# A change to a kernel

A Trainium2 kernel in raw Bass. Each change is traced through the code before it is run; then its result is given, and at the end why.

## The inputs

From the reference program:

~~~python
D_MODEL = 1024
BATCH = 1
SEQ = 512
DEPTH = 2
DEC_BATCH = 8
DEC_SEQ = 4
PAST_LEN = 4096
PAGE_SIZE = 128
N_EVEN = (DEPTH + 1) // 2
N_ODD = DEPTH // 2
N_VMIX = max(N_ODD - 1, 0)
MIX_A = D_MODEL // 2
H_A = 4
DV_A = MIX_A // H_A
DK_A = DV_A // 2
KA_DIM = H_A * DK_A
GK_RANK = 16
GK_NORM = 16.0
MIX_B = D_MODEL - MIX_A
H_B = 4
DV_B = MIX_B // H_B
N_B = 128
KB_DIM = H_B * N_B
SPLIT_SIZES = (KA_DIM, KA_DIM, MIX_A, MIX_A, GK_RANK, KB_DIM, KB_DIM, MIX_B, MIX_B)
IN_EVEN = sum(SPLIT_SIZES)
CHUNK = 64
LB_FLOOR = 1e-20
N_C = 64
H_C = D_MODEL // N_C
D_DECAY_LORA = 64
D_AAA_LORA = 64
D_MV_LORA = 32
D_GATE_LORA = 128
FFN_DIM = -(-8 * D_MODEL // (3 * 256)) * 256
PLE_DIM = 256
RMS_EPS = 1e-6
GN_EPS = 64e-5
kernel_name = 'gla_hgrn2_rwkv7_hybrid_step'
~~~

The reference program's inputs, by name, type and shape:

~~~text
x_prompt: float32 [1, 512, 1024]
x_sample: float32 [8, 4, 1024]
p_prompt: float32 [2, 1, 512, 256]
p_sample: float32 [2, 8, 4, 256]
state_gla: float32 [1, 8, 4, 64, 128]
state_hgrn: float32 [1, 8, 4, 128, 128]
state_rwkv: float32 [1, 8, 16, 64, 64]
state_shift: float32 [1, 8, 1024]
norm_mix: float32 [2, 1024]
norm_ffn: float32 [2, 1024]
norm_ple: float32 [2, 1024]
norm_final: float32 [1024]
w_in_even: float32 [1, 1024, 3600]
w_gk2: float32 [1, 16, 256]
b_gk: float32 [1, 256]
gla_norm: float32 [1, 128]
hgrn_gamma: float32 [1, 512]
hgrn_norm: float32 [1, 128]
w_out_even: float32 [1, 1024, 1024]
rw_mu: float32 [1, 6, 1024]
rw_wr: float32 [1, 1024, 1024]
rw_wk: float32 [1, 1024, 1024]
rw_wv: float32 [1, 1024, 1024]
rw_wo: float32 [1, 1024, 1024]
rw_w0: float32 [1, 1024]
rw_w1: float32 [1, 1024, 64]
rw_w2: float32 [1, 64, 1024]
rw_a0: float32 [1, 1024]
rw_a1: float32 [1, 1024, 64]
rw_a2: float32 [1, 64, 1024]
rw_v0: float32 [0, 1024]
rw_v1: float32 [0, 1024, 32]
rw_v2: float32 [0, 32, 1024]
rw_g1: float32 [1, 1024, 128]
rw_g2: float32 [1, 128, 1024]
rw_kk: float32 [1, 1024]
rw_ka: float32 [1, 1024]
rw_rk: float32 [1, 16, 64]
rw_lnw: float32 [1, 1024]
rw_lnb: float32 [1, 1024]
w_ffn_gate: float32 [2, 1024, 2816]
w_ffn_up: float32 [2, 1024, 2816]
w_ffn_down: float32 [2, 2816, 1024]
w_ple: float32 [2, 256, 1024]
w_ple_gate: float32 [2, 1024, 1024]
~~~

## The kernel

This version passes the check below. Parts that the changes do not touch are left out, as marked.

~~~python
from contextlib import ExitStack
import numpy as np
import concourse.bass as bass
from concourse import mybir
F32 = mybir.dt.float32
F32R = mybir.dt.float32r
ACT = mybir.ActivationFunctionType
ALU = mybir.AluOpType
ds = bass.ds
P = 128
D = 1024
KT = D // P
TP = 512
NB, ST = 8, 4
TS = NB * ST
# ... lines 16 to 37 left out
    def done(self, step):
        self.n += 1
        assert (self.name, step) not in self.seen, (self.name, step)
        self.seen[self.name, step] = self.n
        return self.sem, 1
# ... lines 43 to 46 left out
    def at(self, step):
        if self.known is not None:
            return self.sem, self.known[self.name, step]
        return self.sem, 1
VEC0 = [("norm_mix", 16), ("norm_ffn", 16), ("norm_ple", 16), ("norm_final", 8), ("b_gk", 2), ("gla_norm", 1),
        ("hgrn_gamma", 4), ("hgrn_norm", 1), ("rw_mu", 48), ("rw_w0", 8), ("rw_a0", 8)]
VEC1 = [("rw_kk", 8), ("rw_ka", 8), ("rw_rk", 8), ("rw_lnw", 8), ("rw_lnb", 8), ("state_shift", 64)]
# ... lines 54 to 59 left out
def even_tables():
# ... lines 61 to 66 left out
    return np.concatenate(masks + [scan_resets(CE), p % TS // ST == np.arange(NB)[None, :],
# ... lines 68 to 72 left out
def odd_tables():
# ... lines 74 to 79 left out
    batch = [s // ST == np.arange(NB)[None, :]]
# ... lines 81 to 106 left out
def trunk(nc, a, o, known, seen, stop=99):
    ctx = ExitStack()
    with ctx:
# ... lines 110 to 121 left out
        xs = sb("x_split", [P, 2 * KT * T], F32R)
# ... lines 123 to 135 left out
        MIXC = 30016
        mix_byte = (nc.sbuf_base + 31) // 32 * 32
        mix = sb("mix", [P, MIXC])
        ps = ctx.enter_context(nc.psum_tensor("ps", [P, 8, 512], F32))
        def col(name, i=0):
            half, at, _ = VCOL[name]
            return vec[:, half, at + i:at + i + 1]
# ... lines 143 to 185 left out
        stage("rw_o", 4, [(W("rw_wo", 0), 0, 256, 0, KT, X), (W("rw_wo", 0), 128, 256, 0, KT, X)])
# ... lines 187 to 203 left out
        def sp_stage(sp, name, between=None):
# ... lines 205 to 216 left out
            else:
                for i in range(n):
                    load(i)
                    if between is not None and i == 0:
                        between(sp)
# ... lines 222 to 242 left out
        def unit_products(pe, name, i, s, ready=None, freed=False, between=None):
            _, _, _, _, kt, (uh, ul) = stages[name][1][s]
            use = used[name][s] + i
            pe.wait_ge(head_ok[s], use + 1)
            pe.wait_ge(rest_ok[s], use + 1)
            pe.wait_ge(bank_free[s], use)
            for k in range(kt):
                if ready is not None:
                    ready(pe, k)
                for w, x, first in ((wh, uh, True), (wh, ul, False), (wl, uh, False)):
                    for h, half in enumerate(token_halves(name)):
                        mm = pe.matmul(ps[:, 2 * s + h, 0:half.stop - half.start], w[:, s, k * P:(k + 1) * P],
                                       x[:, k, half], start=first and k == 0, stop=k == kt - 1 and w is wl)
                if freed and k < kt - 1:
                    mm.then_inc(x_free, 1)
                if between is not None and k == kt // 2:
                    between()
            mm.then_inc(mm_ok[s], 1)
        def pe_stage(pe, name, ready=None, freed=False, between=None):
            n, units = stages[name]
            def products(i, last):
                for s in range(len(units)):
                    unit_products(pe, name, i, s, freed=freed and last and s == len(units) - 1)
            first = 0
            if ready is not None:
                for s in range(len(units)):
                    unit_products(pe, name, 0, s, ready if s == 0 else None, freed and n == 1,
                                  between if s == 0 else None)
# ... lines 271 to 276 left out
        def cols(at, *shape):
            n = int(np.prod(shape))
            ap = mix[:, at:at + n]
# ... lines 280 to 310 left out
        sst = [alias[:, 768:1792], alias[:, 1792:2816]] + [cols(34 * T + 5 * D + i * NB * DV, NB * DV) for i in range(3)]
        sst.append(cols(30 * T, NB * DV))
        sst = [ap.rearrange("p (b v) -> p b v", b=NB) for ap in sst]
        vx = alias[:, 2816:4864].rearrange("p (a b v) -> p a b v", a=2, b=NB)
# ... lines 315 to 321 left out
        batE = tab[:, 7 * CE + T:7 * CE + T + NB]
        same_step = tab[:, 7 * CE + T + NB:7 * CE + T + NB + TS]
# ... lines 324 to 338 left out
        def sp_vectors(sp):
            sp.dma_start(ones[:, :], a["ident"][:, P:2 * P]).then_inc(*E0.dma.loaded("o"))
            sp.dma_start(tab[:, 0:7 * CE + T + NB + TS], a["even_tables"]).then_inc(*E0.dma.loaded("t"))
            for half, table in enumerate((VEC0, VEC1)):
                at = 0
                for name, n in table:
# ... lines 345 to 348 left out
                    elif len(shape) == 2:
                        flat = flat.rearrange("i (r c) -> (i r) c", c=P)
                    elif name == "rw_rk":
                        flat = flat.rearrange("i (r e) c -> (i r) (e c)", e=2)
                    elif len(shape) == 3:
# ... lines 354 to 463 left out
        class Norm:
            def __init__(self, name, gain, before, number=None, at=MIXC - 4 * T, out=None):
                self.s, self.gain, self.before, self.number, self.out = Section(f"norm_{name}"), gain, before, number, out
                self.sq, self.sum, self.rs = cols(at, 2, T), cols(at + 2 * T, T), cols(at + 3 * T, T)
# ... lines 468 to 476 left out
        def add_squares(dve, n, s, t):
            dve.wait_ge(sq_ok, t + (n.squares + 1))
            dve.wait_ge(sum_ok, t + (n.sums + 1))
            dve.tensor_tensor(n.sum, n.sum, n.sq[:, s, :], ALU.add).then_inc(sum_ok, 1)
        def act_norm(act, n):
# ... lines 482 to 489 left out
            act.activation(two(n.rs), ps[:, 4:6, 0:TH], ACT.Ln, bias=eps_rms, scale=1.0 / D).then_inc(*s.act.done("ln"))
            act.wait_ge(*s.act.at("ln"))
            act.activation(n.rs, n.rs, ACT.Exp, scale=-0.5).then_inc(*s.act.done("rstd"))
# ... lines 493 to 498 left out
        def scaled(eng, signal, n, k):
            if n.out is not None:
                eng.scalar_tensor_tensor(out=n.out[:, k, :], in0=hT[:, k, :], scalar=n.gain(k), in1=n.rs, op0=ALU.mult,
# ... lines 502 to 505 left out
            eng.tensor_tensor(n.y[:, k % 3, :], hT[:, k, :], n.rs, ALU.mult).then_inc(*signal.done(f"y{k}"))
        def dve_norm(dve, n):
            s = n.s
            for k in range(KT if n.number is None else 0):
# ... lines 510 to 512 left out
                else:
                    dve.wait_ge(*s.dve.at(f"sum{k - 1}"))
                    dve.tensor_tensor(n.sum, n.sum, n.sq[:, k % 2, :], ALU.add).then_inc(*s.dve.done(f"sum{k}"))
# ... lines 516 to 562 left out
        def act_rstd(act, n):
            act.wait_ge(*n.s.pe.at("mean"))
            act.activation(two(n.rs), ps[:, 6:8, 0:TH], ACT.Ln, bias=eps_rms, scale=1.0 / D).then_inc(*n.s.act.done("ln"))
            act.wait_ge(*n.s.act.at("ln"))
            act.activation(n.rs, n.rs, ACT.Exp, scale=-0.5).then_inc(*n.s.act.done("rstd"))
# ... lines 568 to 600 left out
        def pe_even_in(pe):
            for u, (name, i, s, last) in enumerate(even_units):
                between = (lambda: value_rows(pe, u - 1)) if u - 1 in value_tile else None
                if u > 0:
                    unit_products(pe, name, i, s, between=between)
# ... lines 606 to 624 left out
        def act_even_in(act):
            act.dma_start(wgk2[0:16, :], a["w_gk2"][0]).then_inc(*E1.dma.loaded("wgk2"))
            decay, exps = act_decay(act), act_scores(act)
            for u, (name, i, s, last) in enumerate(even_units):
# ... lines 629 to 631 left out
                elif name == "q_b":
                    act.activation(two(qq[:, 2 + 2 * i + s, :]), out2(s), ACT.Copy).then_inc(bank_free[s], 1)
                elif u in value_tile:
                    t = value_tile[u]
                    act.activation(two(vT[:, t, :]), out2(s), ACT.Copy).then_inc(*E1.act.done(f"v{t}"))
                elif name in ("g_a", "g_b"):
# ... lines 638 to 648 left out
                for _ in range(steps_after.get(u, 0)):
# ... lines 650 to 653 left out
        def dve_even_in(dve):
            decay, factor = dve_decay(dve), dve_factors(dve)
            for u, (name, i, s, last) in enumerate(even_units):
# ... lines 657 to 667 left out
                if u == 5:
                    dve.wait_ge(*E1.pe.at("gk2"))
                    for k in range(2):
                        dve.tensor_scalar(two(lg[:, k, :]), ps[:, 4 + 2 * k:6 + 2 * k, 0:TH], col("b_gk", k), None,
                                          ALU.add).then_inc(*E1.dve.done(f"z{k}"))
# ... lines 673 to 676 left out
                for _ in range(steps_after.get(u, 0)):
# ... lines 678 to 687 left out
        def dve_decay(dve):
# ... lines 689 to 698 left out
            step(dve.tensor_scalar(lb_om, lb, -1.0, 1.0, ALU.mult, ALU.add), "lbo")
# ... lines 700 to 714 left out
            for t in range(4):
                dve.tensor_scalar(lg[:, 2 + t, :], soft[:, 2 + t, :], lb_1m[:, t:t + 1], None, ALU.add).then_inc(
                    *E2.dve.done(f"l1{t}"))
            dve.wait_ge(*E2.dve.at("l13"))
            step(dve.tensor_scalar(lb_c, lb_c, -40.0 * float(np.log(2.0)), None, ALU.add), "c")
# ... lines 720 to 728 left out
            for t in range(4):
                dve.scalar_tensor_tensor(out=lg[:, 2 + t, :], in0=lg[:, 2 + t, :], scalar=lb_c[:, t:t + 1],
                                         in1=soft[:, 2 + t, :], op0=ALU.max, op1=ALU.add).then_inc(
# ... lines 732 to 744 left out
        def scan(dve, kt):
            dve.wait_ge(*E2.dve.at("gla" if kt < 2 else f"lf{kt - 2}"))
            dve.tensor_tensor_scan(lg[:, kt, :], resetE, lg[:, kt, :], 0.0, ALU.mult, ALU.add).then_inc(
# ... lines 748 to 781 left out
        def pool_scores(pool):
# ... lines 783 to 792 left out
            for kt in range(KTILES):
# ... lines 794 to 798 left out
                for lo, n, c in ((0, NCE, CE), (TP, NB, ST)):
# ... lines 800 to 818 left out
        def masked(dve, j):
# ... lines 820 to 824 left out
            for q in range(4):
# ... lines 826 to 833 left out
                if q > 0:
                    dve.wait_ge(*E3.dve.at(f"m{h}_{q}"))
                    dve.tensor_tensor(mt[:, 0, 0:nl * 256], mt[:, 0, 0:nl * 256], out, ALU.add).then_inc(
                        *E3.dve.done(f"a{h}_{q}"))
            dve.wait_ge(*E3.dve.at(f"a{h}_3"))
            dve.tensor_tensor(pT[:, h, 0:4, :], mt[:, 0, 0:256].rearrange("p (c t) -> p c t", c=4),
                              mt[:, 0, 256:512].rearrange("p (c t) -> p c t", c=4), ALU.add).then_inc(
# ... lines 841 to 845 left out
            dve.tensor_tensor(mt[0:TS, 1, 0:32], mt[0:TS, 1, 0:32], mt[0:TS, 1, 32:64], ALU.add).then_inc(
                *E3.dve.done(f"s2{h}"))
            dve.wait_ge(*E3.dve.at(f"s2{h}"))
            dve.tensor_tensor(pT[row_group(h):row_group(h) + TS, h, 4, 0:TS], mt[0:TS, 1, 0:32], mt[0:TS, 1, 64:96], ALU.add).then_inc(
                *E3.dve.done(f"ps{h}"))
        def dve_ends(dve, kt):
# ... lines 852 to 856 left out
            dve.tensor_copy(ebl[:, kt, NCE:NCE + NB], b[:, TP:T].rearrange("p (n c) -> p n c", c=ST)[:, :, ST - 1]
# ... lines 858 to 990 left out
        def pe_carried_samples(pe):
# ... lines 992 to 994 left out
            for kt in range(KTILES):
                pe.wait_ge(*loads4[kt].at(f"ss{kt}"))
                for b in range(NB):
# ... lines 998 to 1032 left out
        def act_chunks(act):
# ... lines 1034 to 1073 left out
            for first in (0, 4):
# ... lines 1075 to 1078 left out
                if first == 0:
                    act.wait_ge(*E5.act.at("ms"))
                    act.activation(rstd_s, rstd_s, ACT.Exp, scale=-0.5).then_inc(*E5.act.done("rs"))
# ... lines 1082 to 1084 left out
        def dve_chunks(dve):
            for c in range(NCE):
                for kt in range(KTILES):
# ... lines 1088 to 1095 left out
                    dve.scalar_tensor_tensor(out=state[(c + 1) % 3][:, kt, :], in0=state[c % 3][:, kt, :],
                                             scalar=ebl[:, kt, c:c + 1], in1=src, op0=ALU.mult,
                                             op1=ALU.add).then_inc(*E4.dve.done(f"s{c}_{kt}"))
                if c == 5:
                    for kt in range(KTILES):
                        dve.wait_ge(*E4.pe.at(f"si{kt}"))
                        dve.wait_ge(*loads4[kt].at(f"ss{kt}"))
                        dve.tensor_tensor(sst[kt], sst[kt], ebl[:, kt, NCE:NCE + NB].unsqueeze(2).to_broadcast([P, NB, DV]),
# ... lines 1104 to 1110 left out
        def new_sample_state(dve, kt, g):
# ... lines 1112 to 1114 left out
            dve.tensor_tensor(new, new, ps[:, kv_banks[kt, g], :], ALU.add).then_inc(
                *E4.dve.done(f"ss{kt}" if g else f"sa{kt}"))
        def dve_normed(dve, h):
            gain = col("gla_norm") if h < HA else col("hgrn_norm")
# ... lines 1119 to 1125 left out
        def dve_normed_samples(dve):
            dve.wait_ge(*E4.act.at("os"))
            dve.wait_ge(*E5.act.at("rs"))
            for lo, hi, gain in ((0, HA, col("gla_norm")), (HA, 8, col("hgrn_norm"))):
                y = oT[:, lo:hi, TP:T]
                dve.scalar_tensor_tensor(out=y, in0=y, scalar=gain, in1=rstd_s[:, lo:hi, :], op0=ALU.mult,
                                         op1=ALU.mult).then_inc(*E5.dve.done(f"ns{lo}"))
            dve.wait_ge(*E5.dve.at(f"ns{HA}"))
            dve.tensor_tensor(oT[:, :, TP:T], oT[:, :, TP:T], gate[:, :, TP:T], ALU.mult).then_inc(*E5.dve.done("ys"))
        def pool_chunks(pool):
# ... lines 1136 to 1154 left out
            for kt in range(KTILES):
                own = qm[:, kt * 256:kt * 256 + 288].rearrange("p (b x) -> p b x", x=TS + ST)[:, :, 0:ST]
                mm = pool.tensor_copy(own, qq[:, kt, TP:T].rearrange("p (b i) -> p b i", b=NB))
            mm.then_inc(*E4.pool.done("qm"))
            for i in range(2):
                pool.tensor_tensor(vx[:, i, :, :], vtok4[:, i, :].unsqueeze(1).to_broadcast([P, NB, DV]),
                                   batE.unsqueeze(2).to_broadcast([P, NB, DV]), ALU.mult).then_inc(
# ... lines 1162 to 1187 left out
        def add_stage(name, ready, norm=None, shared=False):
# ... lines 1189 to 1211 left out
            def dve_part(dve):
                if norm is not None:
                    clear_sum(dve, norm)
                def body(i, last):
                    for s in range(2):
                        dve.wait_ge(mm_ok[s], used[name][s] + i + 1)
                        h = hT[:, ds(2 * i + s, 1), :].rearrange("p one (h t) -> p (one h) t", h=2)
                        dve.tensor_tensor(h, h, out2(s), ALU.add).then_inc(bank_free[s], 1)
# ... lines 1220 to 1236 left out
        norm_f0 = Norm("ffn0", lambda k: col("norm_ffn", k), "up00", 0)
# ... lines 1238 to 1248 left out
        norm_o = Norm("mix1", lambda k: col("norm_mix", 8 + k), "rw_r", 2, out=cols(21760, KT, T))
        norm_f1 = Norm("ffn1", lambda k: col("norm_ffn", 8 + k), "up10", 3, at=21760)
        yT = cols(4 * T, KT, T)
        ytok = cols(12 * T, 5, D)
        norm_y = Norm("final", lambda k: col("norm_final", k), "final", 5, out=yT)
# ... lines 1254 to 1257 left out
        def tail_of(i):
# ... lines 1259 to 1261 left out
            norm_p = Norm(f"ple{i}", lambda k: col("norm_ple", 8 * i + k), f"ple{i}", 3 * i + 1)
# ... lines 1263 to 1301 left out
            def up(half):
                name = f"up{i}{half}"
                base = FT * (2 * i + half) + 1
                def pe_part(pe):
                    if half == 0:
                        pe_stage(pe, name, tile_ready(norm_f), between=lambda: pe_mean(pe, norm_f))
# ... lines 1308 to 1320 left out
                def dve_part(dve):
                    if half == 0:
                        dve.wait_ge(*norm_f.s.act.at("rstd"))
                    def body(j, last):
                        dve.wait_ge(mm_ok[0], used[name][0] + j + 1)
                        dve.wait_ge(prod_ok, base + j)
                        dve.tensor_tensor(two(act_out), two(norm_f.rs), out2(0), ALU.mult).then_inc(bank_free[0], 1)
# ... lines 1328 to 1330 left out
                        dve.tensor_tensor(two(prod), two(norm_f.rs), out2(1), ALU.mult).then_inc(bank_free[1], 1)
# ... lines 1332 to 1348 left out
            def pe_ple(pe):
                for j, it, s in tiles:
                    unit_products(pe, name, it, s, tile_ready(norm_p) if j == 0 else None,
                                  between=(lambda: pe_mean(pe, norm_p)) if j == 0 else None)
# ... lines 1353 to 1380 left out
            def dve_ple(dve):
                dve.wait_ge(*norm_p.s.act.at("rstd"))
                clear_sum(dve, norm_n)
                for j, it, s in tiles:
# ... lines 1385 to 1387 left out
                    dve.tensor_tensor(two(sig_out[:, s, :]), two(norm_p.rs), out2(s), ALU.mult).then_inc(bank_free[s], 1)
# ... lines 1389 to 1397 left out
                    dve.tensor_tensor(hT[:, j, :], hT[:, j, :], prod, ALU.add).then_inc(added_ok, 1)
# ... lines 1399 to 1403 left out
        rs_of = lambda tt: norm_y.rs[0:(P if tt < 4 else TS), tt:tt + 1]
# ... lines 1405 to 1416 left out
        def act_final(act):
            gained(act, KT - 1)
            act.wait_ge(*F.pe.at("mean"))
            for rows, at in ((slice(0, P), slice(0, 4)), (slice(0, TS), slice(4, 5))):
                act.activation(norm_y.rs[rows, at], ps[rows, 7, at], ACT.Ln, bias=eps[rows, 0:1],
                               scale=1.0 / D).then_inc(*F.act.done(f"ln{at.start}"))
            act.wait_ge(*F.act.at("ln4"))
            for rows, at in ((slice(0, P), slice(0, 4)), (slice(0, TS), slice(4, 5))):
                act.activation(norm_y.rs[rows, at], norm_y.rs[rows, at], ACT.Exp, scale=-0.5).then_inc(
# ... lines 1426 to 1492 left out
        O2 = Section("odd_quads")
        O3 = Section("odd_gate")
        tiles_k = mix[:, 0:8704].rearrange("p (k x) -> p k x", k=KT)
# ... lines 1496 to 1500 left out
        qrF = mix[:, 8704:17408].rearrange("p (i s t) -> p i s t", i=KT, s=2)
        by64 = lambda ap: ap.rearrange("p (n t) -> p n t", t=CP)
        dx = cols(17408, KT, T)
        v_prompt = mix[:, 17408:21504].rearrange("p (i k b t) -> p i b k t", i=KT // 2, k=NCP, b=2)
        v_sample = mix[:, 21504:21760].rearrange("p (i t) -> p i t", i=KT)
        v_of = lambda t: v_prompt[:, t // 2, t % 2]
        xn = cols(21760, KT, T)
        hs = mix[:, 0:8704].rearrange("p (i b x) -> p i b x", i=KT // 2, b=2)[:, :, :, 0:NB * NC].rearrange(
            "p i b (n v) -> p i b n v", n=NB)
# ... lines 1510 to 1513 left out
        omka = mix[:, SC0 + 7 * T:SC0 + 7 * T + KT]
        shT = mix[:, SC0 + 7 * T + 8:SC0 + 7 * T + 88]
        hst = mix[:, SC0:SC0 + 512].rearrange("p (i v) -> p i v", i=KT)
        rb = mix[:, SC0 + 512:SC0 + 1024]
        lio = mix[:, SC0 + 1536:SC0 + 1536 + 1024]
        rts = mix[:, SC0 + 2560:SC0 + 3072].rearrange("p (i s t) -> p i s t", i=KT, s=2)
# ... lines 1520 to 1524 left out
        quad = nc.alloc_sbuf_tensor_at("odd_quad", [P, 8704], F32, offset=xs_byte)
# ... lines 1526 to 1535 left out
        def pool_low(pool):
# ... lines 1537 to 1551 left out
            for k in range(KT):
                for m, at in ((0, 1), (1, 4)):
                    side = slice(64 * m, 64 * m + 64)
                    pool.tensor_scalar(down_dx[k][:, side], down_x[k][:, side], col("rw_mu", 8 * at + k), None,
# ... lines 1556 to 1558 left out
        def pe_r(pe):
# ... lines 1560 to 1581 left out
            for u in range(2, KT):
                unit_products(pe, "rw_r", u // 2, u % 2, low_rank(u), u == KT - 1)
# ... lines 1584 to 1590 left out
        def low_rank(u):
            def up(pe, k):
                for at, i in low_tiles.get(u, ()):
                    if at == k:
# ... lines 1595 to 1598 left out
                        for b, r, name in ((4, slice(0, 64), "w2"), (6, slice(64, P), "a2")):
                            if i > 0:
                                pe.wait_ge(*O0.act.at(f"{name[0]}{i - 1}"))
                            elif name == "a2":
# ... lines 1603 to 1608 left out
        def act_r(act):
            x_head(act, "rw_r")
            for u in range(KT):
# ... lines 1612 to 1623 left out
                for _, k in low_tiles.get(u + 1, ()):
# ... lines 1625 to 1627 left out
                    act.activation(two(t_of(k)), ps[:, 4:6, 0:TH], ACT.Sigmoid, bias=col("rw_w0", k)).then_inc(
                        *O0.act.done(f"w{k}"))
                    act.wait_ge(*O0.pe.at(f"a2{k}"))
                    act.activation(two(a_of(k)), ps[:, 6:8, 0:TH], ACT.Sigmoid, bias=col("rw_a0", k)).then_inc(
# ... lines 1632 to 1636 left out
        def normal(dve, k):
            dve.scalar_tensor_tensor(out=xn[:, k, :], in0=hT[:, k, :], scalar=norm_o.gain(k), in1=norm_o.rs, op0=ALU.mult,
# ... lines 1639 to 1648 left out
        def dve_r(dve):
# ... lines 1650 to 1660 left out
            for u in range(KT):
# ... lines 1662 to 1666 left out
                if u == 0:
# ... lines 1668 to 1670 left out
                    dve.tensor_scalar(omka, vec[:, 1, VCOL["rw_ka"][1]:VCOL["rw_ka"][1] + KT], -1.0, 1.0, ALU.mult,
                                      ALU.add).then_inc(*O0.dve.done("omka"))
# ... lines 1673 to 1675 left out
                for _, k in low_tiles.get(u, ()):
                    decay_sums(dve, k)
        def decay_sums(dve, k):
            dve.wait_ge(*O0.act.at(f"w{k}"))
            dve.tensor_tensor_scan(qrF[:, k, 1, :], resetO, t_of(k), 0.0, ALU.mult, ALU.add).then_inc(*O0.dve.done(f"b{k}"))
# ... lines 1681 to 1698 left out
        def mixed(dve, name, k):
            if k >= 3:
                dve.wait_ge(*O1.dve.at(f"{name}l{k - 3}"))
            elif name != seq[0]:
                dve.wait_ge(*O1.dve.at(f"{seq[seq.index(name) - 1]}l{KT - 1}"))
            dve.scalar_tensor_tensor(out=slots_of(name)[k % 3], in0=two(dx[:, k, :]),
                                     scalar=col("rw_mu", 8 * mixes[name] + k), in1=two(xn[:, k, :]), op0=ALU.mult,
                                     op1=ALU.add).then_inc(*O1.dve.done(f"{name}y{k}"))
# ... lines 1707 to 1740 left out
        def act_k(act):
            for i, s, t, last in units_of("rw_k"):
# ... lines 1743 to 1751 left out
                act.activation(two(e1), out2(s), ACT.Square, scale=col("rw_kk", t)).then_inc(*O1.act.done(f"sq{t}"))
                if t > 0:
                    act.wait_ge(*O1.dve.at(f"end{t - 1}"))
                act.activation(two(t1), out2(s), ACT.Copy, scale=col("rw_kk", t)).then_inc(*O1.act.done(f"k{t}"))
# ... lines 1756 to 1764 left out
        def act_v(act):
            for i, s, t, last in units_of("rw_v"):
                act.wait_ge(mm_ok[s], used["rw_v"][s] + i + 1)
                ahead(act_head, act, "rw_v", s, i, last)
                if t == 1:
# ... lines 1770 to 1772 left out
                    act.activation(n16, n16, ACT.Exp, scale=-0.5, bias=bias17[0:HC]).then_inc(*O1.act.done("rs"))
        def pe_k(pe):
            for i, s, t, last in units_of("rw_k"):
                unit_products(pe, "rw_k", i, s, x_ready("rw_k") if t == 0 else None, t == KT - 1)
# ... lines 1777 to 1781 left out
            unit_products(pe, "rw_v", 0, 0, x_ready("rw_v"))
            k_sums(pe, KT - 1)
            for i, s, t, last in units_of("rw_v")[1:]:
                unit_products(pe, "rw_v", i, s)
# ... lines 1786 to 1794 left out
        spread_n = mix[0:HC, SC0 + 2 * T:SC0 + 2 * T + D]
        def spread_norm(pe, t):
            if t == 0:
                pe.wait_ge(*O1.act.at("rs"))
# ... lines 1799 to 1819 left out
        def dve_k(dve):
            for i, s, t, last in units_of("rw_k"):
# ... lines 1822 to 1830 left out
                dve.tensor_scalar(t2, a_of(t), col("rw_ka", t), omka[:, t:t + 1], ALU.mult,
                                  ALU.add).then_inc(*O1.dve.done(f"f{t}"))
# ... lines 1833 to 1839 left out
                dve.scalar_tensor_tensor(out=t2s, in0=t2, scalar=col("rw_rk", t), in1=r_of(t), op0=ALU.mult,
# ... lines 1841 to 1867 left out
        def dve_v(dve):
            for i, s, t, last in units_of("rw_v"):
# ... lines 1870 to 1873 left out
                dve.tensor_copy(v_of(t).rearrange("p (h k) t -> p h k t", h=2), ps[:, 2 * s:2 * s + 2, 0:TP // 2].rearrange(
# ... lines 1875 to 1900 left out
        id32 = mix[:, SC0 + 3072:SC0 + 3072 + CO]
        id64 = mix[:, SC0 + 3104:SC0 + 3104 + CP]
        g2, spread = quad[:, 0:D], quad[0:HC, D:2 * D]
        free = mix[:, 21760:24320]
        aTs = [free[:, 0:512], quad[:, 0:512]]
        bTs = [[free[:, 512:1024], free[:, 1024:1536]], [quad[:, 512:1024], quad[:, 1024:1536]]]
        xTs = [free[:, 1536:2048], quad[:, 1536:2048]]
        xxs = [free[:, 2048:2560], quad[:, 2048:2560]]
        pps = [mix[:, 24832:25344], quad[:, 2560:3072]]
        xT2s = [mix[:, 25344:25600], quad[:, 3072:3328]]
        sAs = [quad[:, 3328:3840], quad[:, 4864:5376]]
        sOs = [quad[:, 3840:4864], quad[:, 5376:6400]]
        vus = [quad[:, at:at + 1024].rearrange("p (i b g v) -> p i b g v", i=4, b=2, g=2) for at in (6400, 7424)]
        sc_sample = mix[:, 25600:26112].rearrange("p (g n t) -> p g n t", g=2, n=4)
        vu_sample = mix[:, SC0 + 1024:SC0 + 1536].rearrange("p (i g v) -> p i g v", i=4, g=2)
        kb_sample = mix[:, 24320:24832].rearrange("p (i b c) -> p i b c", i=KT // 2, b=2)
# ... lines 1917 to 1925 left out
        def parts_of(m):
            if m == SAMPLE:
                return [("sc", 0), ("P", 2), ("X", 2), ("vt", 0), ("kt", 0)] + [("st", b) for b in range(2, NB)] + [
# ... lines 1929 to 1943 left out
        def in_chunk(streams, n, slot):
# ... lines 1945 to 1950 left out
            if slot == 3:
                for _ in streams.get(n + 1, ()):
# ... lines 1953 to 1962 left out
        def pe_stream(pe, m):
            if m == 0:
                for s in range(2):
                    pe.wait_ge(bank_free[s], used["rw_o"][s])
# ... lines 1967 to 1969 left out
            for kind, x in parts_of(m):
# ... lines 1971 to 1976 left out
                elif kind == "aT":
# ... lines 1978 to 1980 left out
                elif kind == "P":
# ... lines 1982 to 1985 left out
                elif kind == "X":
# ... lines 1987 to 1991 left out
                elif kind == "A":
# ... lines 1993 to 1995 left out
                elif kind == "O":
# ... lines 1997 to 2001 left out
                elif kind == "vt":
                    for i in range(KT // 2):
                        at = 17408 + 1024 * i + P * m
                        mm = pe.transpose(bank(i // 2)[:, (i % 2) * P:(i % 2 + 1) * P], mix[:, at:at + P], ident[:, :])
                elif kind == "kt":
# ... lines 2007 to 2019 left out
        def pe_sample_part(pe, kind, bank):
# ... lines 2021 to 2026 left out
            elif kind == "vt":
# ... lines 2028 to 2030 left out
            elif kind == "kt":
# ... lines 2032 to 2034 left out
            elif kind == "P":
# ... lines 2036 to 2039 left out
            elif kind == "X":
# ... lines 2041 to 2044 left out
            else:
                pe.wait_ge(*O2.act.at("st6"))
                pe.wait_ge(*O2.dve.at("st7"))
                for b in range(NB):
# ... lines 2049 to 2056 left out
        def act_stream(act, m):
            par = m % 2
            for kind, x in parts_of(m):
# ... lines 2060 to 2063 left out
                elif m < SAMPLE and (kind == "P" or kind == "A"):
                    other_rows(act, m, x - 1 if kind == "P" else LEVELSP)
                if "act" in readers(m, kind, x):
# ... lines 2067 to 2069 left out
                    elif m == SAMPLE and kind == "P":
                        dst, src = pps[0][:, 0:P], ps[:, bank_of(m, 0), 0:P]
                    elif m == SAMPLE and kind == "vt":
                        dst, src = vu_sample, ps[:, bank_of(m, 0), :].rearrange("p (i g v) -> p i g v", i=4, g=2)
                    elif m == SAMPLE:
                        dst, src = kb_sample.rearrange("p i b c -> p i (b c)"), ps[:, bank_of(m, 0), :].rearrange(
                            "p (i c) -> p i c", i=KT // 2)
                    elif kind == "vt":
                        dst, src = values_in(m, 0)
                    elif kind == "kt":
# ... lines 2080 to 2124 left out
        def dve_stream(dve, m):
# ... lines 2126 to 2134 left out
            for kind, x in parts_of(m):
# ... lines 2136 to 2141 left out
                if "dve" in readers(m, kind, x):
# ... lines 2143 to 2146 left out
                    elif kind == "rts":
# ... lines 2148 to 2151 left out
                    elif kind == "sc":
# ... lines 2153 to 2161 left out
                    elif m == SAMPLE:
                        dve.tensor_tensor(xTs[0][:, 0:P], xTs[0][:, 0:P], ps[:, bank_of(m, 0), 0:P], ALU.subtract).then_inc(
                            *O2.dve.done(name))
                    elif kind == "X":
# ... lines 2166 to 2171 left out
                    elif kind == "A":
# ... lines 2173 to 2176 left out
                    elif kind == "O":
# ... lines 2178 to 2186 left out
        def pool_stream(pool, m):
# ... lines 2188 to 2192 left out
            for kind, x in parts_of(m):
                if kind == "st" and x + 2 < NB:
# ... lines 2195 to 2308 left out
                *O2.act.done(f"o{n}"))
            go_on(3)
        def dve_chunk(dve, n, go_on):
            go_on(0)
            go_on(1)
            dve.wait_ge(*O2.pe.at(f"U{n}"))
            dst = vus[n % 2][half(1), :, 0] if n < SAMPLE else vu_sample[96:128]
            src = ps[half(1) if n < SAMPLE else slice(96, 128), 2:4, 256:512].rearrange("p g (i v) -> p g i v", i=4)
            dve.tensor_scalar(dst.rearrange("p i g v -> p g i v"), src, -1.0, None, ALU.mult).then_inc(*O2.dve.done(f"U{n}"))
            go_on(2)
            if n == SAMPLE:
                return
            dve.wait_ge(*O2.pe.at(f"o{n}"))
            if n > 0:
                dve.tensor_tensor(hst_b, hst_b, state_sum, ALU.add).then_inc(*O2.dve.done(f"h{n}"))
            else:
                dve.tensor_copy(hst_b, state_sum).then_inc(*O2.dve.done(f"h{n}"))
            dve.wait_ge(*O2.dve.at(f"h{n}"))
            by4 = hst.rearrange("p (s i) v -> p s i v", s=2)
            dve.tensor_tensor(by4, by4, wc[:, :, :, NCP + n:NCP + n + 1].to_broadcast([P, 2, 4, NC]), ALU.mult).then_inc(
                *O2.dve.done(f"H{n}"))
            go_on(3)
        def pool_chunk(pool, n, go_on):
            for slot in range(4):
                go_on(slot)
        vux2 = [quad[:, 2048 + 512 * k:2560 + 512 * k] for k in range(4)]
        new_bank = lambda i: 6 + i % 2
        late_tiles = [KT, *range(KT)]
        def pe_new_states(pe, i):
            if i > 0:
                pe.wait_ge(*O2.dve.at(f"ns{2 * i - 1}"))
            for g in range(2):
                pe.wait_ge(*O2.pool.at(f"vx{2 * i + g}"))
                for p in range(2):
                    r, c = slice(64 * p, 64 * p + 64), g ^ p
                    mm = pe.matmul(ps[64 * c:64 * c + 64, new_bank(p), :], kb_sample[r, i, c, :],
                                   vux2[(2 * i + g) % 4][r, :], start=True, stop=True)
            mm.then_inc(*O2.pe.done(f"ns{i}"))
        def pe_state_rows(pe, b):
            if b == 0:
                pe.wait_ge(*O2.dve.at(f"ns{KT - 1}"))
            else:
                pe.wait_ge(*O2.act.at(f"so{b - 1}"))
            for i in range(KT):
                src = hs[:, i // 2, i % 2, b, :] if b < NB else hst[:, i, :]
                mm = pe.transpose(ps[0:64, 6 + i // 4, (i % 4) * P:(i % 4 + 1) * P], src, ident[:, :])
            mm.then_inc(*O2.pe.done(f"so{b}"))
        def pool_masked_values(pool):
            pool.wait_ge(*O2.act.at(f"U{NCP}"))
            pool.wait_ge(*O2.dve.at(f"U{NCP}"))
            for k in range(KT):
                if k >= 4:
                    pool.wait_ge(*O2.pe.at(f"ns{k // 2 - 2}"))
                pool.tensor_tensor(vux2[k % 4].rearrange("p (b v) -> p b v", b=NB),
                                   vu_sample[:, k // 2, k % 2, :].unsqueeze(1).to_broadcast([P, NB, NC]),
                                   batO.unsqueeze(2).to_broadcast([P, NB, NC]), ALU.mult).then_inc(
                    *O2.pool.done(f"vx{k}"))
        def new_state(dve, i):
            dve.wait_ge(*O2.pe.at(f"ns{i // 2}"))
            h = hs[:, i // 2, i % 2, :, :]
            dve.tensor_tensor(h, h, ps[:, new_bank(i), :].rearrange("p (b v) -> p b v", b=NB), ALU.add).then_inc(
                *O2.dve.done(f"na{i}"))
            dve.wait_ge(*O2.dve.at(f"na{i}"))
            dve.tensor_tensor(h, h, wc[:, i // 4, i % 4, 16:24].unsqueeze(2).to_broadcast([P, NB, NC]), ALU.mult).then_inc(
                *O2.dve.done(f"ns{i}"))
        def act_state_rows(act, b):
            act.wait_ge(*O2.pe.at(f"so{b}"))
            if b >= 2:
                act.wait_ge(slot_out[b % 2], 16 * (b // 2))
            else:
                act.wait_ge(*O2.pe.at(f"st{NB - 2 + b}"))
            act.activation(lio[64 * (b % 2):64 * (b % 2) + 64, :].rearrange("p (h k) -> p h k", h=2), ps[0:64, 6:8, :],
                           ACT.Copy).then_inc(*O2.act.done(f"so{b}"))
        def pool_out(pool):
            pool.wait_ge(*O2.pe.at(f"o{NCP - 1}"))
            pool.dma_start(g2, a["rw_g2"][0]).then_inc(*O3.dma.loaded("g2"))
            pool.dma_start(spread, a["head_spread"]).then_inc(*O3.dma.loaded("all"))
            pool_masked_values(pool)
            for b in range(NB + 1):
                pool.wait_ge(*O2.act.at(f"so{b}"))
                dst = o["rwkv_sample"][0, b] if b < NB else o["rwkv_prompt"][0, 0]
# ... lines 2390 to 2392 left out
        in_gaps = [nc.alloc_sbuf_tensor_at(f"odd_late_{k}", [P, 2, 2 * T], F32R, offset=mix_byte + 4 * (4 * T * k + NB * NC))[
            :, :, 0:NB * NC] for k in range(3)]
        gate_w, spread_r = in_gaps[0:2], in_gaps[2]
        gsh, gsl = (nc.alloc_sbuf_tensor_at(name, [P, T], F32R, offset=mix_byte + 4 * (2 * T * k + NB * NC))
                    for name, k in (("gate_x_head", 6), ("gate_x_rest", 7)))
        sum_x = nc.alloc_sbuf_tensor_at("head_sum_split", [P, 2, T], F32R, offset=mix_byte + 4 * 24832)
        s16h, s16l = sum_x[0:HC, 0, :], sum_x[0:HC, 1, :]
        tile_of = lambda w, k: w[:, k // 4, (k % 4) * P:(k % 4 + 1) * P]
        in_two = lambda ap: ap.rearrange("p (b x) -> p b x", b=2)
        lnw, lnb = (vec[:, VCOL[n][0], VCOL[n][1]:VCOL[n][1] + KT] for n in ("rw_lnw", "rw_lnb"))
        def values_of(i):
            return qrF[:, :, 0, TP:T] if i == KT else qrF[:, i, 0, 0:TP]
        def factors_of(i):
            return qrF[:, :, 1, TP:T] if i == KT else qrF[:, i, 1, 0:TP]
        def late_bank(first, i):
            bank = ps[:, first + late_tiles.index(i) % 2, :]
            return bank[:, 0:KT * TS].rearrange("p (k t) -> p k t", k=KT) if i == KT else bank
        def pe_late(pe):
            pe.wait_ge(*O2.act.at(f"o{NCP}"))
            for q in range(KT + 2):
                if q <= KT:
                    if q >= 2:
                        pe.wait_ge(*O3.dve.at(f"xc{late_tiles[q - 2]}"))
                    pe.matmul(late_bank(0, late_tiles[q]), same, values_of(late_tiles[q]), start=True, stop=True).then_inc(
                        *O3.pe.done(f"mean{late_tiles[q]}"))
                if q >= 1:
                    pe_variance(pe, q - 1)
# ... lines 2420 to 2427 stand in the diff
            i = late_tiles[q]
            pe.wait_ge(*O3.act.at(f"sq{i}"))
            if q >= 2:
                pe.wait_ge(*O3.act.at(f"ln{late_tiles[q - 2]}"))
            pe.matmul(late_bank(2, i), same, factors_of(i), start=True, stop=True).then_inc(*O3.pe.done(f"var{i}"))
        def pe_bonus(pe, q):
            i = late_tiles[q]
            if q == 0:
                pe.wait_ge(*O3.act.at("heads"))
                pe.wait_ge(*O3.dve.at("rests"))
                for k in range(KT):
                    for x, first in ((s16h, True), (s16l, False)):
                        mm = pe.matmul(ps[:, 4, k * TS:(k + 1) * TS], tile_of(spread_r[0:HC], k), x[:, TP:T],
                                       start=first, stop=not first)
            else:
                pe.wait_ge(*O3.dve.at(f"bo{late_tiles[q - 1]}"))
                for x, first in ((s16h, True), (s16l, False)):
                    mm = pe.matmul(ps[:, 4, :], tile_of(spread_r[0:HC], i), x[:, 0:TP], start=first, stop=not first)
            mm.then_inc(*O3.pe.done(f"bonus{i}"))
        def pe_gate_factor(pe, i):
            if i < KT:
                pe.wait_ge(*O3.dve.at((f"bo{KT - 1}", f"y{KT}", *(f"y{k}" for k in range(KT)))[i]))
            for k in range(KT) if i == KT else (i,):
                out = ps[:, 5, k * TS:(k + 1) * TS] if i == KT else ps[:, 4 + i % 2, :]
                t = slice(TP, T) if i == KT else slice(0, TP)
                pe.matmul(out, tile_of(gate_w[0], k), gsh[:, t], start=True, stop=False)
                pe.matmul(out, tile_of(gate_w[0], k), gsl[:, t], start=False, stop=False)
                mm = pe.matmul(out, tile_of(gate_w[1], k), gsh[:, t], start=False, stop=True)
            mm.then_inc(*O3.pe.done(f"g{i}"))
        def act_late(act):
            act.wait_ge(*O3.dma.at("all"))
            act.wait_ge(*O1.dve.at("s16"))
            act.activation(s16h, s16, ACT.Copy)
            act.activation(spread_r[0:HC], in_two(spread), ACT.Copy)
            act.activation(gsh[:, :], gs, ACT.Copy)
            act.activation(gate_w[0], in_two(g2), ACT.Copy).then_inc(*O3.act.done("heads"))
            for q in range(KT + 3):
                if q <= KT:
                    act_square(act, late_tiles[q])
                if q >= 2:
                    act_log(act, late_tiles[q - 2])
                if q == 6:
                    act.wait_ge(*O3.act.at("ln3"))
                    act.activation(factors_of(KT), factors_of(KT), ACT.Exp, scale=-0.5)
                    act.activation(qrF[:, 0:4, 1, 0:TP], qrF[:, 0:4, 1, 0:TP], ACT.Exp, scale=-0.5).then_inc(
# ... lines 2473 to 2484 stand in the diff
        def act_log(act, i):
            act.wait_ge(*O3.pe.at(f"var{i}"))
            act.activation(factors_of(i), late_bank(2, i), ACT.Ln, bias=eps_gn, scale=1.0 / NC).then_inc(
                *O3.act.done(f"ln{i}"))
        def dve_late(dve):
            for q in range(KT + 2):
                if q <= KT:
                    i = late_tiles[q]
                    x = values_of(i)
                    dve.wait_ge(*O3.pe.at(f"mean{i}"))
                    dve.scalar_tensor_tensor(out=x, in0=late_bank(0, i), scalar=-1.0 / NC, in1=x, op0=ALU.mult,
                                             op1=ALU.add).then_inc(*O3.dve.done(f"xc{i}"))
                if q == 1:
                    dve.wait_ge(*O3.act.at("heads"))
                    dve.tensor_tensor(s16l, s16, s16h.bitcast(F32), ALU.subtract)
                    dve.tensor_tensor(gsl[:, :], gs, gsh.bitcast(F32)[:, :], ALU.subtract)
                    dve.tensor_tensor(gate_w[1], in_two(g2), gate_w[0].bitcast(F32), ALU.subtract).then_inc(
# ... lines 2502 to 2526 stand in the diff
                mm = dve.tensor_tensor(v_sample, v_sample, ps[:, 4, 0:KT * TS].rearrange("p (k t) -> p k t", k=KT), ALU.mult)
            else:
                mm = dve.tensor_tensor(v_of(i), v_of(i), ps[:, 4, :].rearrange("p (k t) -> p k t", k=KT), ALU.mult)
            mm.then_inc(*O3.dve.done(f"bo{i}"))
        def dve_late_samples(dve):
            x, gate = values_of(KT), ps[:, 5, 0:KT * TS].rearrange("p (k t) -> p k t", k=KT)
            dve.wait_ge(*O3.act.at("rs0"))
            dve.wait_ge(*O3.pe.at(f"g{KT}"))
            for n, (other, op) in enumerate(((factors_of(KT), ALU.mult), (lnw.unsqueeze(2).to_broadcast([P, KT, TS]), ALU.mult),
                                             (lnb.unsqueeze(2).to_broadcast([P, KT, TS]), ALU.add), (v_sample, ALU.add),
                                             (gate, ALU.mult))):
                name = f"y{KT}" if n == 4 else f"late{n}"
                dve.tensor_tensor(x, x, other, op).then_inc(*O3.dve.done(name))
                dve.wait_ge(*O3.dve.at(name))
        def late_rest(dve, k):
            dve.wait_ge(*O3.act.at(f"h{k}"))
            dve.tensor_tensor(xl[:, k, :], qrF[:, k, 0, :], xh[:, k, :].bitcast(F32), ALU.subtract).then_inc(
                *O3.dve.done(f"l{k}"))
# ... lines 2545 to 2562 stand in the diff
                ahead(act_head, act, "rw_o", s, i, u >= KT - 2)
                act.wait_ge(bank_free[s], used["rw_o"][s] + i + 1)
                square(act, norm_f1, s, u)
            act_unscaled(act, norm_f1, "rw_o")
            act_rstd(act, norm_f1)
        def dve_rw_o(dve):
            clear_sum(dve, norm_f1)
            for u in range(KT):
                i, s = u // 2, u % 2
                dve.wait_ge(mm_ok[s], used["rw_o"][s] + i + 1)
                h = two(hT[:, u, :])
                dve.tensor_tensor(h, h, out2(s), ALU.add).then_inc(bank_free[s], 1)
# ... lines 2575 to 2580 stand in the diff
            eng.wait_ge(slot_out[0], 16 * (NB // 2 + 1))
            eng.wait_ge(slot_out[1], 16 * (NB // 2))
        odd_late = []
        odd_late += [dict(tensor=lambda e: all_chunks(e, pe_stream, pe_chunk), scalar=lambda e: all_chunks(e, act_stream, act_chunk),
                          vector=lambda e: all_chunks(e, dve_stream, dve_chunk),
                          gpsimd=lambda e: all_chunks(e, pool_stream, pool_chunk))]
        odd_late += [
            dict(tensor=pe_late, scalar=act_late, vector=dve_late, gpsimd=pool_out),
            dict(tensor=pe_rw_o, scalar=lambda e: (act_rw_o(e), states_out(e)), vector=lambda e: (dve_rw_o(e), states_out(e))),
        ]
        OUTS = 2 + 5
        tail_parts = [tail_of(0), tail_of(1)]
        todo = [
            dict(sync=sp_x),
            dict(sync=lambda e: [sp_stage(e, n, sp_vectors if n == "f_b" else None) for n in order[:order.index("rw_r")]]),
            dict(vector=first_counts),
            dict(tensor=pe_embed, scalar=act_embed, vector=dve_embed, gpsimd=pool_embed),
            dict(tensor=pe_even_in, scalar=act_even_in, vector=dve_even_in, gpsimd=pool_scores),
            dict(tensor=pe_chunks, scalar=act_chunks, vector=dve_chunks, gpsimd=pool_chunks),
            dict(scalar=act_gate, vector=dve_gate),
            dict(tensor=out_even[0], scalar=out_even[1], vector=out_even[2]),
            dict(scalar=hgrn_states_out, vector=hgrn_states_out),
        ] + tail_parts[0] + [
            dict(sync=lambda e: [sp_stage(e, n) for n in order[order.index("rw_r"):order.index("rw_o") + 1]]),
        ] + odd_parts + odd_late + [
            dict(sync=lambda e: [sp_stage(e, n) for n in order[order.index("rw_o") + 1:]]),
# ... lines 2607 to 2636 left out
_INS = ["x_prompt", "x_sample", "p_prompt", "p_sample", "state_gla", "state_hgrn", "state_rwkv", "state_shift",
        "norm_mix", "norm_ffn", "norm_ple", "norm_final", "w_in_even", "w_gk2", "b_gk", "gla_norm", "hgrn_gamma",
        "hgrn_norm", "w_out_even", "rw_mu", "rw_wr", "rw_wk", "rw_wv", "rw_wo", "rw_w0", "rw_w1", "rw_w2", "rw_a0",
        "rw_a1", "rw_a2", "rw_g1", "rw_g2", "rw_kk", "rw_ka", "rw_rk", "rw_lnw", "rw_lnb", "w_ffn_gate", "w_ffn_up",
        "w_ffn_down", "w_ple", "w_ple_gate"]
_OUTS = [("y_prompt", (1, TP, D)), ("y_sample", (NB, ST, D)), ("gla_prompt", (1, 1, HA, DKA, DV)),
         ("hgrn_prompt", (1, 1, HB, NBK, DV)), ("rwkv_prompt", (1, 1, HC, NC, NC)), ("shift_prompt", (1, 1, D)),
         ("gla_sample", (1, NB, HA, DKA, DV)), ("hgrn_sample", (1, NB, HB, NBK, DV)),
         ("rwkv_sample", (1, NB, HC, NC, NC)), ("shift_sample", (1, NB, D))]
# ... lines 2646 to 2667 left out
~~~

## The check

Each version is built for the chip and then run in the instruction-level simulator with its race detector on. The run must end, and the outputs must be finite and agree with the reference within bounds. A version can fail by a data race, a semaphore race, a deadlock, NaN or inf, wrong values, a read of memory that it has not written, or a refusal by the build. The simulator fills memory that was never written with NaN and refuses most reads of bytes that still belong to an earlier tile.

## Change 1, to the kernel above

~~~diff
--- before.py
+++ after.py
@@ -2420,8 +2420,6 @@
                     pe_bonus(pe, q - 1)
                 if q == 2:
                     pe_gate_factor(pe, KT)
-                if q in (2, 4, 6, 8):
-                    pe_new_states(pe, (q - 2) // 2)
             for i in range(2):
                 pe_gate_factor(pe, i)
         def pe_variance(pe, q):
@@ -2473,12 +2471,9 @@
                         *O3.act.done("rs0"))
             act.wait_ge(*O3.act.at(f"ln{KT - 1}"))
             act.activation(qrF[:, 4:8, 1, 0:TP], qrF[:, 4:8, 1, 0:TP], ACT.Exp, scale=-0.5).then_inc(*O3.act.done("rs4"))
-            act.wait_ge(*O2.pe.at("ns3"))
             for i in range(KT):
                 act.wait_ge(*O3.dve.at(f"y{i}"))
                 act.activation(xh[:, i, :], qrF[:, i, 0, :], ACT.Copy).then_inc(*O3.act.done(f"h{i}"))
-                if i in (2, 4, 6):
-                    act_state_rows(act, i // 2 - 1)
         def act_square(act, i):
             act.wait_ge(*O3.dve.at(f"xc{i}"))
             act.activation(factors_of(i), values_of(i), ACT.Square).then_inc(*O3.act.done(f"sq{i}"))
@@ -2502,25 +2497,29 @@
                         *O3.dve.done("rests"))
                 if q >= 1:
                     dve_bonus(dve, late_tiles[q - 1])
-                if q in (2, 4, 6, 8):
-                    new_state(dve, q - 2)
-                    new_state(dve, q - 1)
+                for i in {7: (0,), 8: (1,), 9: (2, 3)}.get(q, ()):
+                    late_normal(dve, i)
             dve_late_samples(dve)
             for i in range(KT):
                 x = values_of(i)
-                by_pairs = x.rearrange("p (k t) -> p k t", k=KT)
-                dve.wait_ge(*O3.act.at(f"rs{i // 4 * 4}"))
-                dve.scalar_tensor_tensor(out=x, in0=x, scalar=col("rw_lnw", i), in1=factors_of(i), op0=ALU.mult,
-                                         op1=ALU.mult).then_inc(*O3.dve.done(f"n{i}"))
-                dve.wait_ge(*O3.dve.at(f"n{i}"))
-                dve.scalar_tensor_tensor(out=by_pairs, in0=by_pairs, scalar=col("rw_lnb", i), in1=v_of(i), op0=ALU.add,
-                                         op1=ALU.add).then_inc(*O3.dve.done(f"on{i}"))
+                if i >= 4:
+                    late_normal(dve, i)
                 dve.wait_ge(*O3.dve.at(f"on{i}"))
                 dve.wait_ge(*O3.pe.at(f"g{i}"))
                 dve.tensor_tensor(x, x, ps[:, 4 + i % 2, :], ALU.mult).then_inc(*O3.dve.done(f"y{i}"))
                 if i > 0:
                     late_rest(dve, i - 1)
             late_rest(dve, KT - 1)
+        def late_normal(dve, i):
+            x = values_of(i)
+            by_pairs = x.rearrange("p (k t) -> p k t", k=KT)
+            dve.wait_ge(*O3.act.at(f"rs{i // 4 * 4}"))
+            dve.scalar_tensor_tensor(out=x, in0=x, scalar=col("rw_lnw", i), in1=factors_of(i), op0=ALU.mult,
+                                     op1=ALU.mult).then_inc(*O3.dve.done(f"n{i}"))
+            dve.wait_ge(*O3.dve.at(f"n{i}"))
+            dve.wait_ge(*O3.dve.at(f"bo{i}"))
+            dve.scalar_tensor_tensor(out=by_pairs, in0=by_pairs, scalar=col("rw_lnb", i), in1=v_of(i), op0=ALU.add,
+                                     op1=ALU.add).then_inc(*O3.dve.done(f"on{i}"))
         def dve_bonus(dve, i):
             dve.wait_ge(*O3.pe.at(f"bonus{i}"))
             if i == KT:
@@ -2545,18 +2544,21 @@
         def o_ready(pe, k):
             if 2 <= k + 2 < KT:
                 pe_gate_factor(pe, k + 2)
-            if k in (2, 4, 6):
-                pe_state_rows(pe, k // 2 - 1)
             pe.wait_ge(*O3.dve.at(f"l{k}"))
+        rows_in = {4: (0, 1), 5: (2, 3), 6: (4, 5, 6), 7: (7, 8)}
+        def states_between(pe, u):
+            if u < 4:
+                pe_new_states(pe, u)
+            for b in rows_in.get(u, ()):
+                pe_state_rows(pe, b)
         def pe_rw_o(pe):
             for u in range(KT):
-                between = (lambda: pe_state_rows(pe, u + 2)) if 1 <= u < KT - 1 else None
-                unit_products(pe, "rw_o", u // 2, u % 2, o_ready if u == 0 else None, between=between)
+                unit_products(pe, "rw_o", u // 2, u % 2, o_ready if u == 0 else None, between=lambda: states_between(pe, u))
         def act_rw_o(act):
             for u in range(KT):
                 i, s = u // 2, u % 2
-                if 1 <= u < KT - 1:
-                    act_state_rows(act, u + 2)
+                for b in rows_in.get(u, ()):
+                    act_state_rows(act, b)
                 act.wait_ge(mm_ok[s], used["rw_o"][s] + i + 1)
                 if u == KT - 1:
                     break
@@ -2575,6 +2577,9 @@
                 if u == KT - 1:
                     break
                 ahead(dve_rest, dve, "rw_o", s, i, u >= KT - 2)
+                if u < 4:
+                    new_state(dve, 2 * u)
+                    new_state(dve, 2 * u + 1)
                 add_squares(dve, norm_f1, s, u)
             dve_unscaled(dve, norm_f1, "rw_o")
         def states_out(eng):
~~~

### Trace

1. The hunks, in order.
 - pe_late: drops `pe_new_states` at q = 2, 4, 6, 8 (banks 6 and 7, `vux2`, `kb_sample`, semaphores vx, ns).
 - act_late: drops `act.wait_ge(*O2.pe.at("ns3"))` in front of the `xh` copies, and drops three `act_state_rows` calls (b = 0, 1, 2).
 - dve_late: drops the `new_state` pairs. `late_normal` for tiles 0 to 3 runs at q = 7, 8, 9, and for 4 to 7 in the later loop, with an added wait on `bo{i}`.
 - o_ready: drops `pe_state_rows` for b = 0, 1, 2.
 - New `rows_in` and `states_between`: `pe_new_states(u)` inside units 0 to 3, and rows 0 to 8 inside units 4 to 7.
 - pe_rw_o and act_rw_o follow `rows_in`.
 - dve_rw_o: `new_state(2u)` and `new_state(2u+1)` for u < 4.

2. `late_normal` moved early. At q = 7 DVE waits on `rs0`. ACT posts `rs0` at its q = 6, after `act_square` of tile late_tiles[6] = 5 and `act_log` of late_tiles[4] = 3. Square 5 needs `xc5`, which DVE posts at its own q = 6. `ln3` needs `var3`, which PE issues at its q = 5, since `pe_variance(q - 1)` takes late_tiles[4]. Neither needs a DVE step from q = 7 on, so no cycle appears. `bo0` is posted at DVE q = 2, `bo1` at 3, `bo2` at 4 and `bo3` at 5, all before their use.

3. Does the early in-place write of `values_of(0)` meet a pending reader? PE read it for `mean0`, and DVE waited on that before `xc0`. ACT read it for `sq0`; PE waited on `sq0` before `var0`, `ln0` waits on `var0`, and the `rs0` Exp follows it. The scale factors in qrF[:, 0:4, 1] are final at `rs0`. `i = 2, 3` at q = 9 lie inside range(KT + 2) = 0..9. Each `on{i}` and `n{i}` name is still posted once. This hunk closes.

4. Can the new placement deadlock? PE unit 0 calls `between` at k = 4, after `l4`. `pe_new_states(0)` waits on vx0 and vx1; Pool posts them after `U{NCP}` from ACT and DVE and the g2 and spread DMA issues, independent of rw_o. DVE in u = 0 waits on mm_ok, posted at the end of that unit, then on ns0, already issued. PE unit 1 waits on DVE `ns1`, posted in DVE's u = 0. Unit 2 needs vx4 and vx5, for which Pool waits on `ns0`; unit 3 needs vx6 and vx7, for which it waits on `ns1`. DVE posts `ns7` in u = 3.

5. Rows: PE unit 4 runs so0 after DVE `ns7`; ACT at u = 4 serves so0 and so1 before its mm_ok wait. The weight head for unit 4 was issued in ACT's u = 2, so PE can enter unit 4. Unit 6 runs b = 4, 5, 6 and unit 7 runs 7, 8; ACT uses the same dictionary. `slot_out` waits depend on the Pool DMAs that follow each `so{b}`. ACT at u = 7 serves rows 7 and 8 before waiting and breaking. Count 2 + 2 + 3 + 2 = 9 = NB + 1. No cycle is visible. The units of rw_o use banks 0 to 3, the gate factors 4 and 5, the states 6 and 7, so the banks stay apart. The `u` in the lambda is called within its own iteration.

6. The removed wait on `ns3`. What did it protect? `quad = nc.alloc_sbuf_tensor_at("odd_quad", [P, 8704], F32, offset=xs_byte)`, while `xs = sb("x_split", [P, 2 * KT * T], F32R)`. With T = 512 + 32 = 544, 2·8·544 = 8704, so `quad` is a second name for x_split. The definitions of `xs_byte`, `xh` and `xl` are left out, but the name, the exact size and the head/rest use point to `xh` being columns 0 to 4351, tile i at 544·i, with `xl` in the other half.

7. `vux2 = [quad[:, 2048 + 512 * k:2560 + 512 * k] for k in range(4)]` covers columns 2048 to 4095. On that layout:
 - xh tile 3: 1632 to 2175, overlaps vux2[0];
 - xh tile 4: 2176 to 2719, overlaps vux2[0] and vux2[1];
 - tiles 5 to 7: 2720 to 4351, overlap vux2[1] to vux2[3].
 The old code had all four `pe_new_states` consume vux2 before ACT wrote any `xh` tile, through `ns3`. The diff does not relocate vux2.

8. Does another chain still order the two? ACT writes `xh[:, i, :]` after `y{i}` from DVE. `y{i}` depends on `on{i}` and `g{i}`; `g{i}` comes from gate matmuls, which wait on bonus and y events. None of these waits on a `vx` of Pool or on an `ns` of PE. Pool's `tensor_tensor` into vux2[0] waits only on `U{NCP}` from ACT and DVE. Thus Pool's write and ACT's write of xh tiles 3 and 4 share bytes with nothing between them.

9. Can a lucky schedule save the data? PE reaches `pe_new_states(0)` in unit 0 at k = 4 only after `pe.wait_ge(*O3.dve.at("l4"))`, and `late_rest(4)` waits on ACT `h4`. So both xh tiles 3 and 4 are already written when PE reads vux2[0]. If Pool wrote first, PE multiplies split activations as masked values; if Pool wrote later, the activations are destroyed. Both orders are bad.

10. A second conflict: after `ns0`, Pool writes vux2[0] again for k = 4, over xh tiles 3 and 4. PE goes on to unit 1, whose products read `uh` = xh of every tile. No PE wait covers vx4 until unit 2, so Pool's write and unit 1's reads of those tiles are unordered. The Trainium skill's overview says the engines run in parallel and synchronize only through semaphores, and warns that unsynced access to the same memory is a hazard.

11. Other operands of the late states: `kb_sample` is mix 24320 to 24831. Norm f1 scratch starts at 21760 and spans 4T = 2176, ending at 23935; `sum_x` starts at 24832. The samples in `hs` occupy 512 of each 1088 columns, and `in_gaps` lies after them. Those do not collide. The place of `wc` is left out.

12. Ranking. Steps 2 to 5 find no deadlock. Steps 8 to 10 find unordered SBUF accesses on every schedule, from the Pool writes of vux2 against the ACT writes of xh, then the Pool rewrite against PE reads. Wrong values would follow, but the race detector meets the overlap first. The forecast is a data race in the x_split bytes; the residual doubt is the unprinted address definition.

Verdict before the run: it fails with a data race (chance of passing: 3 in 100).

### Result

The version failed with a data race.

~~~text
RaceCondition: Single-core race (core 0)
WRITE(x_split) without proper synchronization with prior op WRITE(odd_quad_57) which is Pool instruction #158, but this WRITE is only synchronized with Pool instructions through #144.
Prior Instruction I-17872 :  PL TensorTensor wait:S[odd_quads_dve]>=157 out=[dt.float32@odd_quad_57_set+2048:[[8704, 128], [1, 512]]] in=[dt.float32@mix_set+27136:[[30016, 128], [0, 8], [1, 64]], dt.float32@tables_set+1056:[[1104, 128], [1, 8], [0, 64]]] op=AluOpType.mult  update:S[odd_quads_pool]++1
Current Instruction I-14431 : ACT Activation wait:S[odd_gate_dve]>=38 out=[dt.float32r@x_split_set+1632:[[8704, 128], [1, 544]]] in=[dt.float32@mix_set+11968:[[30016, 128], [1, 544]], 0, 1, 0] func=ActivationFunctionType.Copy  update:S[odd_gate_act]++1
~~~

## Trying a fix

Step 8 found it: Pool's `vux2[0]` (offset 2048, 512 columns) meets ACT's `xh` tile 3 (1632, 544 columns) in `x_split`. A repair must move `vux2`; factor tiles 0 to 3 of `qrF` are spent after DVE's `n3`, a wait Pool needs.

~~~diff
--- before.py
+++ after.py
@@ -2332,5 +2332,5 @@
             for slot in range(4):
                 go_on(slot)
-        vux2 = [quad[:, 2048 + 512 * k:2560 + 512 * k] for k in range(4)]
+        vux2 = [qrF[:, k, 1, 0:TP] for k in range(4)]
         new_bank = lambda i: 6 + i % 2
         late_tiles = [KT, *range(KT)]
@@ -2355,4 +2355,5 @@
             mm.then_inc(*O2.pe.done(f"so{b}"))
         def pool_masked_values(pool):
+            pool.wait_ge(*O3.dve.at("n3"))
             pool.wait_ge(*O2.act.at(f"U{NCP}"))
             pool.wait_ge(*O2.dve.at(f"U{NCP}"))
~~~

`vux2` leaves `x_split`, so both the ACT copies and unit 1's reads are clear of Pool. Waiting for `n3` covers the last reads of the four factor tiles; the sample columns from TP on stay untouched. No cycle appears, because Pool issues the g2 and spread loads first and DVE reaches `n3` without any `vx`. The remaining risk is a left-out user of these mix columns during rw_o, or a second fault in the moved states, such as the place of `wc`. Chance of passing: 83 in 100.

The patched version passed the check.

The run confirms that the moved `vux2` and the `n3` wait clear the race, and the check reports no second fault; the patched version was not run on a chip. Neither hunk was tested alone. The patch cures the fault: the buffers leave `x_split`, and the moved states and rows stay. Even the first masked product now waits for DVE's `n3`. Moving `vux2` is a must only while the new states stay in `rw_o`: before the change their products ended before any `xh` write.

## Why change 1 failed

The rule is the Trainium skill's: engines are ordered only by semaphores, so accesses of two engines to the same SBUF bytes, under one name or two, need a chain of waits between them when at least one is a write. Before the change, `act.wait_ge(*O2.pe.at("ns3"))` was that chain: every `vux2` product was finished before any `xh` write.

A chip would be harmed: when PE reads `vux2[0]`, either masked values or activations have been overwritten.

The trace in hindsight. The forecast was right, by the real cause. Steps 6 to 8 decided it: the alias, the overlap and the missing chain from Pool to ACT. Step 8 is too broad in saying that no gate matmul waits on a `vx`: `g7` is issued in `o_ready` at k = 5, behind `pe_new_states(0)` in PE's queue, so `y7` does follow vx0 and vx1. Its conclusion for tiles 3 and 4 stands, since `g3` and `g4` are issued before that call. Step 6 inferred the place of `xh` from left-out lines; the message settles it for tile 3. The second conflict of step 10, Pool's k = 4 rewrite against unit 1's reads of `xh`, was not reported; the patched version does not have it, since `vux2` no longer lies in `quad`. Step 5's weight-head timing also rested on left-out lines.

To carry over. When work that uses a scratch buffer is moved later and a wait is removed with it, list every name laid over that buffer's bytes and check that every write of those bytes is still ordered against the moved writes and reads, and every read of them against the moved writes.
